# A change to a kernel

A Trainium2 kernel in raw Bass. Each change is traced through the code before it is run; then its result is given, and at the end why.

## The inputs

From the reference program:

~~~python
D_MODEL = 1024
BATCH = 1
SEQ = 2048
DEPTH = 1
GRID_W = 64
CTX_LEN = 256
MIX_W = D_MODEL
HEAD_DIM = 64
GDN_W = MIX_W // 2
HGRN_W = MIX_W - GDN_W
GDN_HEADS = GDN_W // HEAD_DIM
HGRN_HEADS = HGRN_W // HEAD_DIM
CONV_W = 3
CHUNK = 64
D_FF = 4 * D_MODEL
N_MOD = 6
EPS = 1e-6
LB_FLOOR = 1e-30
IN_SIZES = (3 * GDN_W, GDN_W, 4 * GDN_HEADS, HGRN_W, HGRN_W, HGRN_W, HGRN_W, HGRN_W)
N_IN = 4 * GDN_W + 4 * GDN_HEADS + 5 * HGRN_W
kernel_name = 'hybrid_gdn_hgrn2_prefix_dit'
_drawn_inputs = setup_inputs
def setup_inputs(seed: int = 0) -> dict:
    key = jax.random.key(seed)
    ks = jax.random.split(key, 20)
    nrm = lambda k, shape, s: jax.random.normal(k, shape, jnp.float32) * s
    x = nrm(ks[0], (BATCH, SEQ, D_MODEL), 1.0)
    c = nrm(ks[1], (BATCH, D_MODEL), 1.0)
    ctx = nrm(ks[2], (BATCH, CTX_LEN, D_MODEL), 1.0)
    c_ctx = nrm(ks[3], (D_MODEL,), 1.0)
    w_mod = nrm(ks[4], (DEPTH, D_MODEL, N_MOD * D_MODEL), D_MODEL ** -0.5)
    b_mod = nrm(ks[5], (DEPTH, N_MOD * D_MODEL), 0.02)
    norm1_g = 1.0 + nrm(ks[6], (DEPTH, D_MODEL), 0.05)
    norm2_g = 1.0 + nrm(ks[7], (DEPTH, D_MODEL), 0.05)
    w_in = nrm(ks[8], (DEPTH, D_MODEL, N_IN), D_MODEL ** -0.5)
    conv_w = nrm(ks[9], (DEPTH, CONV_W, 3 * GDN_W), CONV_W ** -0.5)
    a_log = jnp.log(jax.random.uniform(ks[10], (DEPTH, 2, GDN_HEADS), jnp.float32, 1.0, 16.0))
    dt_bias = jnp.log(jnp.expm1(jax.random.uniform(ks[11], (DEPTH, 2, GDN_HEADS), jnp.float32, 1e-3, 1e-1)))
    gdn_norm_g = 1.0 + nrm(ks[12], (DEPTH, HEAD_DIM), 0.05)
    hgrn_norm_g = 1.0 + nrm(ks[13], (DEPTH, HEAD_DIM), 0.05)
    lb_logits = nrm(ks[14], (DEPTH, 2, HGRN_W), 0.5)
    w_out = nrm(ks[15], (DEPTH, MIX_W, D_MODEL), MIX_W ** -0.5)
    w_mlp1 = nrm(ks[16], (DEPTH, D_MODEL, D_FF), D_MODEL ** -0.5)
    w_mlp2 = nrm(ks[17], (DEPTH, D_FF, D_MODEL), D_FF ** -0.5)
    final_g = 1.0 + nrm(ks[18], (D_MODEL,), 0.05)
    return {'x': x, 'c': c, 'ctx': ctx, 'c_ctx': c_ctx, 'w_mod': w_mod, 'b_mod': b_mod,
            'norm1_g': norm1_g, 'norm2_g': norm2_g, 'w_in': w_in, 'conv_w': conv_w,
            'a_log': a_log, 'dt_bias': dt_bias, 'gdn_norm_g': gdn_norm_g, 'hgrn_norm_g': hgrn_norm_g,
            'lb_logits': lb_logits, 'w_out': w_out, 'w_mlp1': w_mlp1, 'w_mlp2': w_mlp2, 'final_g': final_g}
def setup_inputs(seed=0):
    import zlib
    import numpy as np
    out = dict(_drawn_inputs(seed))
    spreads = {}
    factors = {'ctx': 6.992, 'c_ctx': 5.646, 'gdn_norm_g': 3.738, 'hgrn_norm_g': 4.815}
    for name, (base, spread) in spreads.items():
        noise = np.random.default_rng([zlib.crc32(name.encode()), seed]).standard_normal(out[name].shape)
        drawn = base * np.exp(spread * noise) if base else spread * noise
        out[name] = __import__('jax').numpy.asarray(drawn.astype(out[name].dtype))
    for name, factor in factors.items():
        out[name] = (out[name] * factor).astype(out[name].dtype)
    return out
~~~

## The kernel

This version passes the check below. Parts that the changes do not touch are left out, as marked.

~~~python
from contextlib import ExitStack
import numpy as np
import concourse.bass as bass
from concourse import mybir
from concourse.alu_op_type import AluOpType as ALU
F32 = mybir.dt.float32
F32R = mybir.dt.float32r
I32 = mybir.dt.int32
ACT = mybir.ActivationFunctionType
AX_X = mybir.AxisListType.X
ds = bass.ds
P = 128
D = 1024
KT = D // P
SEQ, CTX = 2048, 256
TOK = CTX + SEQ
HD = 64
HEADS = 8
PAIRS = HEADS // 2
GRID_W = 64
ROWS = SEQ // GRID_W
CH = 64
NCH = TOK // CH
CCH = CTX // CH
# ... lines 25 to 29 left out
TB = 512
# ... lines 31 to 33 left out
V_BMOD, V_G1, V_G2, V_GF, V_CONV, V_LB, V_GDN, V_HGRN, V_END = 0, 48, 56, 64, 72, 108, 116, 117, 118
# ... lines 35 to 38 left out
def constants():
# ... lines 40 to 46 left out
    u, w, back = r % CH, c % CH, c // CH == 1
# ... lines 48 to 50 left out
    for k, s in enumerate((2, 4, 8, 16, 32)):
        blk = u // (2 * s) == w // (2 * s)
# ... lines 53 to 64 left out
def prime(eng, *sems):
    for s in sems:
        eng.sem_inc(s, 1)
def phase_mod(nc, e):
    with ExitStack() as ctx:
        def sb(n, s, dt=F32):
            return ctx.enter_context(nc.sbuf_tensor(n, s, dt))
        def sem(n):
            return ctx.enter_context(nc.semaphore(n))
# ... lines 74 to 195 left out
def phase_norm(nc, e):
    with ExitStack() as ctx:
        def sb(n, s, dt=F32):
            return ctx.enter_context(nc.sbuf_tensor(n, s, dt))
        def sem(n):
            return ctx.enter_context(nc.semaphore(n))
# ... lines 202 to 204 left out
        rt = sb("n_rt", [P, TB])
# ... lines 206 to 209 left out
        sq_ready, sq_used, sum_ready = sem("n_sq_ready"), sem("n_sq_used"), sem("n_sum")
        root_ready, inv_ready, ht_ready, hi_ready, full_ready, lo_ready = (
# ... lines 212 to 217 left out
        with nc.Block() as block:
            @block.sync
            def _(sp):
                def one(b, i, n, g0, s0):
                    if i is not None:
                        sp.wait_ge(x_turned, b * KT)
                    src = e.ctx[0] if i is None else e.x[0][ds(i * TB, TB), :]
# ... lines 225 to 246 left out
            def _(act):
                prime(act, xt_out)
                def one(b, i, n, g0, s0):
# ... lines 250 to 255 left out
                    if i is not None:
                        act.wait_ge(xt_ready, (b + 1) * KT)
                        act.dma_start(e.xT[:, :, ds(i * TB, TB)].rearrange("k p t -> p k t"), xt[:, :, :]).then_inc(xt_out, 16)
# ... lines 259 to 261 left out
                    nc.scalar.activation(rt[:, 0:n], pq[:, 0:n], ACT.Sqrt, bias=e.eps[:, :], scale=1.0 / D).then_inc(root_ready, 1)
                    for k in range(KT):
                        act.wait_ge(ht_ready, b * KT + (k + 1))
                        off = 0 if i is None else i * TB + CTX
                        nc.scalar.activation(e.h_hi[:, k, ds(off, n)], ht[:, k % 2, 0:n], ACT.Identity,
                                             bias=e.mod[:, s0 + k:s0 + k + 1],
                                             scale=e.gain[:, g0 + k:g0 + k + 1]).then_inc(hi_ready, 1)
                blocks(act, one)
            @block.vector
            def _(dve):
                def one(b, i, n, g0, s0):
                    for k in range(KT):
# ... lines 274 to 276 left out
                        dve.tensor_tensor(sq[:, k % 2, 0:n], xt[:, k, 0:n], xt[:, k, 0:n], ALU.mult).then_inc(sq_ready, 1)
                    dve.wait_ge(root_ready, b + 1)
                    dve.reciprocal(rt[:, 0:n], rt[:, 0:n]).then_inc(inv_ready, 1)
                    dve.wait_ge(inv_ready, b + 1)
                    off = 0 if i is None else i * TB + CTX
                    def parts(k):
                        dve.wait_ge(hi_ready, b * KT + (k + 1))
                        dve.tensor_scalar(ht[:, k % 2, 0:n], ht[:, k % 2, 0:n], e.gain[:, g0 + k:g0 + k + 1],
                                          e.mod[:, s0 + k:s0 + k + 1], ALU.mult, ALU.add).then_inc(full_ready, 1)
                        dve.wait_ge(full_ready, b * KT + (k + 1))
                        dve.tensor_tensor(e.h_lo[:, k, ds(off, n)], ht[:, k % 2, 0:n],
                                          e.h_hi[:, k, ds(off, n)].bitcast(F32), ALU.subtract).then_inc(lo_ready, 1)
                    for k in range(KT):
                        if i is not None or k >= 2:
                            dve.wait_ge(lo_ready, b * KT + (k - 1))
                        dve.tensor_tensor(ht[:, k % 2, 0:n], xt[:, k, 0:n], rt[:, 0:n], ALU.mult).then_inc(ht_ready, 1)
                        if k:
                            parts(k - 1)
                    parts(KT - 1)
                blocks(dve, one)
KINDS = [("q", 0, True), ("k", 512, True), ("v", 1024, True), ("ga", 1536, False),
         ("hq", 2080, False), ("hff", 2592, True), ("hfb", 3104, True), ("hv", 3616, True), ("gb", 4128, False)]
AB_COL, AB_W = 2048, 4 * HEADS
TILES = 4
PW = TOK + 4
def phase_project(nc, e):
    with ExitStack() as ctx:
        def sb(n, s, dt=F32):
            return ctx.enter_context(nc.sbuf_tensor(n, s, dt))
        def sem(n):
            return ctx.enter_context(nc.semaphore(n))
# ... lines 308 to 315 stand in the diff
        pg = ctx.enter_context(nc.psum_tensor("p_pg", [P, 5, 512], F32))
        pn = ctx.enter_context(nc.psum_tensor("p_pn", [P, 3, 512], F32))
# ... lines 318 to 349 stand in the diff
                    b.mul += 2 * TILES
                b.acty += n * TILES
# ... lines 352 to 375 stand in the diff
        with nc.Block() as block:
            @block.sync
            def _(sp):
                sp.dma_start(raw[:, 0, :, 0:AB_W], win[:, :, AB_COL:AB_COL + AB_W]).then_inc(w_in[0], 16)
                sp.dma_start(raw[:, 1], win[:, :, 0:P]).then_inc(w_in[1], 16)
# ... lines 381 to 387 stand in the diff
                    if j == 0:
                        for d in range(2):
                            r = src[row + 8 * d:row + 8 * d + 8, 0:TOK]
# ... lines 391 to 408 stand in the diff
                            step = {"ga": 2 * P + AB_W, "gb": 0}.get(kind, 2 * P)
                            nxt = i * step + (col + (u + 2) * P) if step else col + (u + 2) * P
                            src = win[:, :, ds(nxt, P)]
# ... lines 412 to 428 stand in the diff
                        for j, (w, h) in enumerate(((whi, e.h_hi), (whi, e.h_lo), (wlo, e.h_hi))):
                            last = nc.tensor.matmul(pg[0:m, bank, 0:n], w[:, q, k, 0:m], h[:, k, hoff:hoff + n],
                                                    start=(k == 0 and j == 0), stop=(k == KT - 1 and j == 2))
                    last.then_inc(group_full, 1)
# ... lines 433 to 467 stand in the diff
                        act.wait_ge(group_full, groups)
                    nc.scalar.activation(whi[:, q, :, 0:m], raw[:, q, :, 0:m], ACT.Copy).then_inc(w_hi, 1)
                split(0, 16, None, AB_W)
# ... lines 471 to 486 stand in the diff
                    with act.Fori(0, TILES // 2) as i:
                        for u in range(2):
                            t = b.tile + u
                            q = (t + 1) % 2
# ... lines 491 to 564 stand in the diff
                dve.wait_ge(ab_d, 1)
                dve.wait_ge(ab_a, 8)
                dve.tensor_tensor(g, g, m, ALU.add).then_inc(ab_d, 1)
                dve.wait_ge(ab_d, 2)
                dve.tensor_scalar(g, g, e.nexpa[:, :], None, ALU.mult).then_inc(ab_d, 1)
                dve.wait_ge(ab_d, 3)
                dve.memset(m, 1.0).then_inc(ab_d, 1)
# ... lines 572 to 658 stand in the diff
    return n0 * per + c if i is None else i * per + (n0 * per + c)
def phase_gdn(nc, e):
    with nc.cleanup_on_exit(), ExitStack() as ctx:
        def sb(n, s, dt=F32):
            return ctx.enter_context(nc.sbuf_tensor(n, s, dt))
        def sem(n):
            return nc.alloc_semaphore(name=n)
        W = [2, PAIRS, CH]
        msk = sb("g_msk", [P, K_PAIR + 1 - K_INCL, P])
        rows = sb("g_rows", [72, 8, P])
        colq = sb("g_colq", [P, 5, NCH, 2, PAIRS])
        glq = sb("g_glq", [P, NCH, 2, 2, 2])
        kqa, kqvb = sb("g_kqa", [P, 2, 2, PAIRS, CH]), sb("g_kqvb", [P, 2, 3, PAIRS, CH])
        grow = sb("g_grow", [P, *W])
        cola, colb, glb = sb("g_cola", [P, 3, 2, PAIRS]), sb("g_colb", [P, 2, 2, PAIRS]), sb("g_glb", [P, 2, PAIRS])
        dd, ee, ei, c1, c1e, c2 = (sb("g_" + n, [P, *W]) for n in ("dd", "ee", "ei", "c1", "c1e", "c2"))
        nn, nn2, tt, tt2, ttb, am, amb = (sb("g_" + n, [P, *W]) for n in ("nn", "nn2", "tt", "tt2", "ttb", "am", "amb"))
# ... lines 676 to 698 left out
        def blocks(k):
            return msk[:, k - K_INCL:k - K_INCL + 2, :].rearrange("p (o k) (w t) -> p o (k w) t", o=1, t=CH).to_broadcast([P, *W])
        def col(t):
            return t.unsqueeze(3).to_broadcast([P, *W])
        def steps(eng, first, body):
            first()
            body(None, 0, True, False, True)
            with eng.Fori(0, NCH - 2) as i:
                body(i, 1, True, True, True)
            body(None, NCH - 1, True, True, False)
# ... lines 709 to 713 left out
        with nc.Block() as block:
            @block.sync
            def _(sp):
# ... lines 717 to 723 left out
                def load_kqa(i, n):
                    for g in range(2):
                        src = e.skqv[:, ds(chunks(i, n)[g], 1), 0:2 * PAIRS]
                        sp.dma_start(kqa[:, g].rearrange("p (c j) a t -> p c (j a t)", c=1),
                                     src.rearrange("p c j t -> p c (j t)")).then_inc(kqa_in, 16)
                def load_kqvb(i, n):
                    for g in range(2):
                        src = e.skqv[:, ds(chunks(i, n)[g], 1)]
                        sp.dma_start(kqvb[:, g].rearrange("p (c j) a t -> p c (j a t)", c=1),
                                     src.rearrange("p c j t -> p c (j t)")).then_inc(kqvb_in, 16)
                def store(i, m):
                    sp.wait_ge(o_ready, at(i, m, 1, 2))
                    for g in range(2):
                        sp.dma_start(e.so[g][ds(chunks(i, m)[g], 1)].rearrange("c p a d -> (c p) a d"), o[:, g]).then_inc(o_out, 16)
                def first():
                    j = 0
                    for src in (e.sgam, e.sbeta):
                        for d in range(2):
                            for a in range(2):
                                c0 = d * CCH + a * (NCH // 2)
# ... lines 744 to 1149 left out
def phase_hgrn_context(nc, e):
    with ExitStack() as ctx:
        def sb(n, s, dt=F32):
            return ctx.enter_context(nc.sbuf_tensor(n, s, dt))
        def sem(n):
            return ctx.enter_context(nc.semaphore(n))
# ... lines 1156 to 1220 left out
        def sb(n, s, dt=F32):
            return ctx.enter_context(nc.sbuf_tensor(n, s, dt))
        def sem(n):
            return nc.alloc_semaphore(name=n)
# ... lines 1225 to 1241 left out
        py = ctx.enter_context(nc.psum_tensor("b_py", [P, PAIRS, C2], F32))
# ... lines 1243 to 1647 left out
        def sb(n, s, dt=F32):
            return ctx.enter_context(nc.sbuf_tensor(n, s, dt))
        def sem(n):
            return ctx.enter_context(nc.semaphore(n))
# ... lines 1652 to 1654 left out
        o, sq, rt = (sb("s_" + n, [P, 2, PAIRS, C2]) for n in ("o", "sq", "rt"))
        yb, gb = sb("s_yb", [P, PAIRS, SEQ]), sb("s_gb", [P, PAIRS, SEQ])
        gate_in, gated, stored = sem("s_gate_in"), sem("s_gated"), sem("s_stored")
        ps = ctx.enter_context(nc.psum_tensor("s_ps", [P, 2, PAIRS, C2], F32))
        pn = ctx.enter_context(nc.psum_tensor("s_pn", [P, 2, PAIRS, C2], F32))
        load = [sem("s_load0"), sem("s_load1")]
        fwd, bwd, full, o_sum, squared, normed, root, inv, done = (
            sem("s_" + n) for n in ("fwd", "bwd", "full", "o", "sq", "nrm", "root", "inv", "done"))
# ... lines 1663 to 1690 left out
            def sums(pe, c):
                pe.wait_ge(squared, c + 1)
                if c >= 2:
                    pe.wait_ge(root, c - 1)
                nc.tensor.matmul(pn[:, c % 2], e.onebd, sq[:, c % 2], start=True, stop=True).then_inc(normed, 1)
# ... lines 1696 to 1759 left out
        def sb(n, s, dt=F32):
            return ctx.enter_context(nc.sbuf_tensor(n, s, dt))
        def sem(n):
            return ctx.enter_context(nc.semaphore(n))
# ... lines 1764 to 1766 left out
        ga, y = sb("y_ga", [P, 2, PAIRS, TB]), sb("y_y", [P, 2, PAIRS, TB])
# ... lines 1768 to 1770 left out
        added, squared, summed, root, inv, scaled, turned, gated = (
            sem("y_" + n) for n in ("add", "sq", "sum", "root", "inv", "scaled", "turned", "gated"))
# ... lines 1773 to 1840 left out
        def sb(n, s, dt=F32):
            return ctx.enter_context(nc.sbuf_tensor(n, s, dt))
        def sem(n):
            return ctx.enter_context(nc.semaphore("o_" + n))
# ... lines 1845 to 1847 left out
        raw = sb("o_raw", [P, 2, KT, P])
        w_hi, w_lo = sb("o_w_hi", [P, 2, KT, P], F32R), sb("o_w_lo", [P, 2, KT, P], F32R)
        ring = sb("o_ring", [P, 2, BT])
        tmp = sb("o_tmp", [P, 4, TB])
        rt = sb("o_rt", [P, H, TB])
        pg = ctx.enter_context(nc.psum_tensor("o_pg", [P, 4, TB], F32))
        pn = ctx.enter_context(nc.psum_tensor("o_pn", [P, H, TB], F32))
        pt = ctx.enter_context(nc.psum_tensor("o_pt", [P, 2, TB], F32))
        w_in, ring_in, out_st = ([sem(n + "0"), sem(n + "1")] for n in ("w_in", "ring_in", "out_st"))
# ... lines 1857 to 1859 left out
        sq_ready, sq_used, sq_summed, root, inv = sem("sq"), sem("sq_used"), sem("sq_summed"), sem("root"), sem("inv")
# ... lines 1861 to 1943 left out
                def sums(n):
                    for h in range(H):
                        pe.wait_ge(sq_used, n + 2 * KT - 1 + h)
                        nc.tensor.matmul(pn[:, h, :], e.ones, rt[:, h, :], start=True, stop=True).then_inc(sq_summed, 1)
# ... lines 1948 to 1996 left out
                def split(u, p, in_no):
                    act.wait_ge(w_in[p], in_no)
                    if not isinstance(u, int) or u >= 2:
                        act.wait_ge(product, 2 * u - 2)
                    nc.scalar.activation(w_hi[:, p], raw[:, p], ACT.Copy).then_inc(w_hi_ready, 1)
# ... lines 2002 to 2058 left out
                def split(u, p):
                    dve.wait_ge(w_hi_ready, u + 1)
                    dve.tensor_tensor(w_lo[:, p], raw[:, p], w_hi[:, p].bitcast(F32), ALU.subtract).then_inc(w_lo_ready, 1)
# ... lines 2062 to 2133 left out
    e.w_in, e.conv_w, e.a_log, e.dt_bias, e.lb_logits = (a[n] for n in ("w_in", "conv_w", "a_log", "dt_bias", "lb_logits"))
# ... lines 2135 to 2139 left out
        def sb(n, s, dt=F32):
            return ctx.enter_context(nc.sbuf_tensor(n, s, dt))
        e.xT = dram("xT", [KT, P, SEQ])
        e.skqv = dram("kqv", [P, NCH + CCH, 3 * PAIRS, CH])
        e.sga, e.sgb = dram("ga", [PAIRS, P, SEQ]), dram("gb", [PAIRS, P, SEQ])
        e.shq, e.shqr, e.shv = dram("hq", [PAIRS, P, SEQ]), dram("hqr", [PAIRS, P, SEQ]), dram("hv", [PAIRS, P, TOK])
        e.shf, e.shk = dram("hf", [HEADS, P, TOK]), dram("hk", [HEADS, P, TOK])
# ... lines 2147 to 2150 left out
        e.ident, e.ones, e.onebd = e.cst[:, K_ID, :], e.cst[:, K_ONE, :], e.cst[:, K_BD, :]
        e.cols, e.mod, e.gain = sb("cols", [P, V_END]), sb("mod", [P, 64]), sb("gain", [P, 24])
        e.lbf, e.onemlb = sb("lbf", [P, 8]), sb("onemlb", [P, 8])
        e.eps, e.eps64 = sb("eps", [P, 1]), sb("eps64", [P, 1])
        e.dtb, e.nexpa = sb("dtb", [AB_W, 1]), sb("nexpa", [AB_W, 1])
# ... lines 2156 to 2178 left out
~~~

## The check

Each version is built for the chip and then run in the instruction-level simulator with its race detector on. The run must end, and the outputs must be finite and agree with the reference within bounds. A version can fail by a data race, a semaphore race, a deadlock, NaN or inf, wrong values, a read of memory that it has not written, or a refusal by the build. The simulator fills memory that was never written with NaN and refuses most reads of bytes that still belong to an earlier tile.

## Change 1, to the kernel above

~~~diff
--- before.py
+++ after.py
@@ -308,8 +308,7 @@
         raw = sb("p_raw", [P, 2, KT, P])
         whi = sb("p_whi", [P, 2, KT, P], F32R)
         wlo = sb("p_wlo", [P, 2, KT, P], F32R)
-        prow = sb("p_row", [P, PW])
-        yrow = sb("p_y", [P, TOK])
+        yrow = [sb("p_y%d" % u, [P, TOK]) for u in range(2)]
         srow = sb("p_s", [P, TOK])
         rt = sb("p_rt", [P, 2, TB])
         par = sb("p_par", [P, 4])
@@ -318,32 +317,38 @@
         w_in = [sem("p_w_in0"), sem("p_w_in1")]
         w_hi, w_lo = sem("p_w_hi"), sem("p_w_lo")
         group_full, group_free = sem("p_full"), sem("p_free")
-        par_ready, conv_a, conv_done, y_ready, y_out = sem("p_par_ready"), sem("p_conv_a"), sem("p_conv"), sem("p_yr"), sem("p_yout")
+        par_ready, begun, conv_a = sem("p_par_ready"), sem("p_begun"), sem("p_conv_a")
+        y_ready = [sem("p_yr%d" % u) for u in range(2)]
+        y_out = [sem("p_yout%d" % u) for u in range(2)]
         act_y, sq_ready, ss_done, root_ready, inv_ready, mul_done = (
             sem("p_acty"), sem("p_sq"), sem("p_ss"), sem("p_root"), sem("p_inv"), sem("p_mul"))
+        ab_out = sem("p_ab_out")
         ab_a, ab_d = sem("p_ab_a"), sem("p_ab_d")
         win = e.w_in[0].rearrange("(k p) n -> p k n", p=P)
         def blocks_of(has_ctx):
             out = [(0, CTX, 0, 1, None)] if has_ctx else []
             return out + [(b + 1, TB, CTX + TB * b, CTX + 2 + TB * b, b) for b in range(NB)]
+        FULL = blocks_of(True)
+        QKV, QK = 3 * TILES, 2 * TILES
+        pgf = pg[:, :, :].rearrange("p b t -> p (b t)")
+        def group_no(m, j):
+            return 5 + 5 * m + j + 1
+        def bank_read(m, j):
+            return group_no(m, (0, 2, 3, 4, 4)[j])
+        def tap(m, w):
+            return e.cols[:, V_CONV + w * QKV + m:V_CONV + w * QKV + m + 1]
         class Count:
             pass
         def walk(one_kind):
             b = Count()
-            b.tile, b.group, b.out, b.ready, b.conv, b.ss, b.acty, b.par, b.mul = 1, 5, 16 * 6, 0, 0, 0, 0, 0, 0
-            for kind, col, has in KINDS:
+            b.tile, b.group, b.out, b.ready, b.acty, b.par, b.mul = 1 + QKV, 5 + 5 * QKV, 64 * QKV // 2, QKV // 2, 5 * QKV, 0, 5 * QK
+            for kind, col, has in KINDS[3:]:
                 one_kind(kind, col, has, b)
                 n = len(blocks_of(has))
                 b.tile += TILES
                 b.group += n * TILES
-                b.out += 16 * TILES * {"q": 4, "k": 4, "v": 4, "hq": 2, "hff": 4, "hfb": 4}.get(kind, 1)
-                b.ready += TILES
-                if kind in ("q", "k", "v"):
-                    b.conv += 5 * TILES
-                    b.par += TILES
-                if kind in ("q", "k"):
-                    b.ss += 5 * TILES
-                    b.mul += 5 * TILES
+                b.out += 16 * TILES // 2 * {"hq": 2, "hff": 4, "hfb": 4}.get(kind, 1)
+                b.ready += TILES // 2
                 if kind in ("hff", "hfb"):
                     b.par += TILES
                 if kind in ("hq", "hff", "hfb"):
@@ -352,24 +357,16 @@
             return b
         def dst_of(kind, i, u):
             t = i * 2 + u
-            if kind in ("q", "k", "v"):
-                out = []
-                for h in range(2):
-                    d = e.skqv[u * HD:(u + 1) * HD, :, ds(i * 2 + ("kqv".index(kind) * PAIRS + h), 1), :]
-                    d = d.rearrange("p c o t -> o p c t")
-                    r = yrow[h * HD:(h + 1) * HD, :].rearrange("p (c t) -> p c t", t=CH)
-                    out += [(d[:, :, 0:NCH], r), (d[:, :, NCH:NCH + CCH], r[:, 0:CCH])]
-                return out
             if kind in ("ga", "gb"):
                 s = e.sga if kind == "ga" else e.sgb
-                return [(s[ds(t, 1), :, :], yrow[:, 0:SEQ])]
+                return [(s[ds(t, 1), :, :], yrow[u][:, 0:SEQ])]
             if kind == "hq":
-                return [(e.shq[ds(t, 1), :, :], yrow[:, 0:SEQ]), (e.shqr[ds(t, 1), :, :], srow[:, 0:SEQ])]
+                return [(e.shq[ds(t, 1), :, :], yrow[u][:, 0:SEQ]), (e.shqr[ds(t, 1), :, :], srow[:, 0:SEQ])]
             if kind == "hv":
-                return [(e.shv[ds(t, 1), :, :], yrow[:, :])]
+                return [(e.shv[ds(t, 1), :, :], yrow[u][:, :])]
             d = 0 if kind == "hff" else 1
             out = []
-            for s, row in ((e.shf, yrow), (e.shk, srow)):
+            for s, row in ((e.shf, yrow[u]), (e.shk, srow)):
                 for h in range(2):
                     out.append((s[ds(t * 2 + h, 1), d * HD:(d + 1) * HD, :], row[h * HD:(h + 1) * HD, :]))
             return out
@@ -381,7 +378,7 @@
                 sp.wait_ge(w_lo, 1)
                 sp.dma_start(raw[:, 0], win[:, :, P:2 * P]).then_inc(w_in[0], 16)
                 sp.wait_ge(ab_a, 5)
-                for j, (row, src) in enumerate(((16, yrow), (0, yrow), (8, prow))):
+                for j, (row, src) in enumerate(((16, yrow[0]), (0, yrow[0]), (8, yrow[1]))):
                     if j:
                         sp.wait_ge(ab_d, 3 + 3 * j)
                     r = src[row:row + (16 if j == 0 else 8), 0:TOK]
@@ -391,18 +388,33 @@
                             dst = e.sbeta[d].rearrange("c h t -> h c t")
                             rc = r.rearrange("h (c t) -> h c t", t=CH)
                             if d == 0:
-                                sp.dma_start(dst[:, 0:NCH], rc).then_inc(y_out, 16)
+                                sp.dma_start(dst[:, 0:NCH], rc).then_inc(ab_out, 16)
                             else:
-                                sp.dma_start(dst[:, CCH:NCH], rc[:, CCH:NCH]).then_inc(y_out, 16)
-                                sp.dma_start(dst[:, NCH:NCH + CCH], rc[:, 0:CCH]).then_inc(y_out, 16)
+                                sp.dma_start(dst[:, CCH:NCH], rc[:, CCH:NCH]).then_inc(ab_out, 16)
+                                sp.dma_start(dst[:, NCH:NCH + CCH], rc[:, 0:CCH]).then_inc(ab_out, 16)
                     else:
                         dst = e.sgam[j - 1].rearrange("c h t -> h c t")
                         rc = r.rearrange("h (c t) -> h c t", t=CH)
                         if j == 1:
-                            sp.dma_start(dst[:, 0:NCH], rc).then_inc(y_out, 16)
+                            sp.dma_start(dst[:, 0:NCH], rc).then_inc(ab_out, 16)
                         else:
-                            sp.dma_start(dst[:, CCH:NCH], rc[:, CCH:NCH]).then_inc(y_out, 16)
-                            sp.dma_start(dst[:, NCH:NCH + CCH], rc[:, 0:CCH]).then_inc(y_out, 16)
+                            sp.dma_start(dst[:, CCH:NCH], rc[:, CCH:NCH]).then_inc(ab_out, 16)
+                            sp.dma_start(dst[:, NCH:NCH + CCH], rc[:, 0:CCH]).then_inc(ab_out, 16)
+                def store(m):
+                    y = yrow[m % 2]
+                    sp.wait_ge(y_ready[m % 2], m // 2 + 1)
+                    k, t = divmod(m, TILES)
+                    for h in range(2):
+                        d = e.skqv[t % 2 * HD:(t % 2 + 1) * HD, :, t // 2 * 2 + (1, 0, 2)[k] * PAIRS + h, :]
+                        r = y[h * HD:(h + 1) * HD, :].rearrange("p (c t) -> p c t", t=CH)
+                        sp.dma_start(d[:, 0:NCH, :], r).then_inc(y_out[m % 2], 16)
+                        sp.dma_start(d[:, NCH:NCH + CCH, :], r[:, 0:CCH]).then_inc(y_out[m % 2], 16)
+                for m in range(QKV):
+                    sp.wait_ge(w_lo, m + 2)
+                    sp.dma_start(raw[:, (m + 1) % 2], win[:, :, (m + 2) * P:(m + 3) * P]).then_inc(w_in[(m + 1) % 2], 16)
+                    if m:
+                        store(m - 1)
+                store(QKV - 1)
                 def one_kind(kind, col, has, b):
                     with sp.Fori(0, TILES // 2) as i:
                         for u in range(2):
@@ -412,17 +424,16 @@
                             sp.wait_ge(w_lo, i * 2 + (b.tile + u + 1))
                             q = (b.tile + u) % 2
                             sp.dma_start(raw[:, q], src).then_inc(w_in[q], 16)
-                            sp.wait_ge(y_ready, i * 2 + (b.ready + u + 1))
+                            sp.wait_ge(y_ready[u], i + (b.ready + 1))
                             for dst, src in dst_of(kind, i, u):
-                                sp.dma_start(dst.rearrange("o p c t -> (o p) c t" if kind in ("q", "k", "v") else "o p t -> (o p) t"),
-                                             src).then_inc(y_out, 16)
+                                sp.dma_start(dst.rearrange("o p t -> (o p) t"), src).then_inc(y_out[u], 16)
                 last = walk(one_kind)
-                sp.wait_ge(y_out, last.out)
+                for u in range(2):
+                    sp.wait_ge(y_out[u], last.out)
                 sp.wait_ge(w_in[0], 16 * 20)
                 sp.wait_ge(w_in[1], 16 * 19)
             @block.tensor
             def _(pe):
-                prime(pe, ss_done)
                 def group(q, blk, m):
                     bank, n, hoff, _, _ = blk
                     for k in range(KT):
@@ -433,35 +444,41 @@
                 pe.wait_ge(w_lo, 1)
                 for blk in blocks_of(True):
                     group(0, blk, AB_W)
+                def sums(m, j):
+                    s = 5 * m + j
+                    pe.wait_ge(sq_ready, s + 1)
+                    if s >= 3:
+                        pe.wait_ge(root_ready, s - 2)
+                    _, w, at, _, _ = FULL[j]
+                    nc.tensor.matmul(pn[:, s % 3, 0:w], e.onebd, srow[:, at:at + w], start=True, stop=True).then_inc(ss_done, 1)
+                for m in range(QKV):
+                    pe.wait_ge(w_lo, m + 2)
+                    for j, blk in enumerate(FULL):
+                        pe.wait_ge(group_free, bank_read(m - 1, j) if m else j + 1)
+                        group((m + 1) % 2, blk, P)
+                        if j == 0 and 1 <= m <= QK:
+                            sums(m - 1, 3)
+                        if j == 1 and 1 <= m <= QK:
+                            sums(m - 1, 4)
+                        if j == 1 and m < QK:
+                            sums(m, 0)
+                        if j == 3 and m < QK:
+                            sums(m, 1)
+                        if j == 4 and m < QK:
+                            sums(m, 2)
                 def one_kind(kind, col, has, b):
                     bl = blocks_of(has)
                     n = len(bl)
-                    def sums(i, u, j):
-                        s = b.ss + 5 * u + j
-                        pe.wait_ge(sq_ready, i * 10 + (s + 1))
-                        pe.wait_ge(root_ready, i * 10 + (1 + (b.ss + 5 * u if j < 3 else s - 2)))
-                        w = bl[j][1]
-                        at = bl[j][2]
-                        nc.tensor.matmul(pn[:, j % 3, 0:w], e.onebd, srow[:, at:at + w],
-                                         start=True, stop=True).then_inc(ss_done, 1)
+                    late = 1 if kind == "ga" else 0
                     with pe.Fori(0, TILES // 2) as i:
                         for u in range(2):
                             pe.wait_ge(w_lo, i * 2 + (b.tile + u + 1))
                             for j, blk in enumerate(bl):
-                                pe.wait_ge(group_free, i * (2 * n) + (b.group + u * n + j - n + 1))
+                                pe.wait_ge(group_free, i * (2 * n) + (b.group + u * n + j - n + 1 + (late if j < 3 else 0)))
                                 group((b.tile + u) % 2, blk, P)
-                                if kind in ("q", "k") and j >= 2:
-                                    if j == 2:
-                                        sums(i, u, 0)
-                                    else:
-                                        sums(i, u, j - 2)
-                            if kind in ("q", "k"):
-                                sums(i, u, 3)
-                                sums(i, u, 4)
                 walk(one_kind)
             @block.scalar
             def _(act):
-                prime(act, root_ready)
                 def split(q, n_in, groups, m=P):
                     act.wait_ge(w_in[q], n_in)
                     if groups is not None:
@@ -471,16 +488,69 @@
                 split(1, 16, None)
                 for j, (bank, n, hoff, _, _) in enumerate(blocks_of(True)):
                     act.wait_ge(group_full, j + 1)
-                    nc.scalar.activation(prow[0:AB_W, hoff:hoff + n], pg[0:AB_W, bank, 0:n], ACT.Identity, bias=e.dtb[:, :])
-                    nc.scalar.activation(yrow[0:AB_W, hoff:hoff + n], pg[0:AB_W, bank, 0:n], ACT.Sigmoid).then_inc(group_free, 1)
+                    nc.scalar.activation(yrow[1][0:AB_W, hoff:hoff + n], pg[0:AB_W, bank, 0:n], ACT.Identity, bias=e.dtb[:, :])
+                    nc.scalar.activation(yrow[0][0:AB_W, hoff:hoff + n], pg[0:AB_W, bank, 0:n], ACT.Sigmoid).then_inc(group_free, 1)
                 act.wait_ge(group_free, 5)
                 act.sem_inc(ab_a, 5)
                 z = srow[0:AB_W, :]
-                nc.scalar.activation(z, prow[0:AB_W, 0:TOK], ACT.Abs).then_inc(ab_a, 1)
+                nc.scalar.activation(z, yrow[1][0:AB_W, :], ACT.Abs).then_inc(ab_a, 1)
                 act.wait_ge(ab_a, 6)
                 nc.scalar.activation(z, z, ACT.Exp, scale=-1.0).then_inc(ab_a, 1)
                 act.wait_ge(ab_a, 7)
                 nc.scalar.activation(z, z, ACT.Ln, bias=e.ones[0:AB_W, 0:1]).then_inc(ab_a, 1)
+                def begin(m, j):
+                    bank, w, at, _, _ = FULL[j]
+                    act.wait_ge(group_full, group_no(m, j))
+                    if j == 0:
+                        if m < 2:
+                            act.wait_ge(ab_out, 16 * 6)
+                        else:
+                            act.wait_ge(y_out[m % 2], 64 * (m // 2))
+                    nc.scalar.activation(yrow[m % 2][:, at:at + w], pg[:, bank, 0:w], ACT.Copy, scale=tap(m, 1)).then_inc(begun, 1)
+                def silu(m, j):
+                    _, w, at, _, _ = FULL[j]
+                    y = yrow[m % 2][:, at:at + w]
+                    act.wait_ge(group_free, group_no(m, j))
+                    nc.scalar.activation(y, y, ACT.Silu).then_inc(act_y, 1)
+                    if m < QK:
+                        act.wait_ge(act_y, 5 * m + j + 1)
+                        if m:
+                            act.wait_ge(ss_done, 5 * (m - 1) + j + 1)
+                        nc.scalar.activation(srow[:, at:at + w], y, ACT.Square).then_inc(sq_ready, 1)
+                def root(m, j):
+                    s = 5 * m + j
+                    w = FULL[j][1]
+                    act.wait_ge(ss_done, s + 1)
+                    if s >= 2:
+                        act.wait_ge(mul_done, s - 1)
+                    f = float(HD) if m < TILES else 1.0
+                    nc.scalar.activation(rt[:, s % 2, 0:w], pn[:, s % 3, 0:w], ACT.Sqrt,
+                                         bias=(e.eps64 if m < TILES else e.eps)[:, :], scale=f).then_inc(root_ready, 1)
+                for m in range(QKV):
+                    split(m % 2, 16 * ((m + 2) // 2 + 1), group_no(m, 0) - 1)
+                    begin(m, 0)
+                    if 1 <= m <= QK:
+                        root(m - 1, 3)
+                    silu(m, 0)
+                    begin(m, 1)
+                    if 1 <= m <= QK:
+                        root(m - 1, 4)
+                    if m < QK:
+                        root(m, 0)
+                    begin(m, 2)
+                    silu(m, 1)
+                    begin(m, 3)
+                    silu(m, 2)
+                    if m < QK:
+                        root(m, 1)
+                    begin(m, 4)
+                    if m < QK:
+                        root(m, 2)
+                    silu(m, 3)
+                    silu(m, 4)
+                    if m >= QK:
+                        act.wait_ge(act_y, 5 * m + 5)
+                        act.sem_inc(y_ready[m % 2], 1)
                 def one_kind(kind, col, has, b):
                     bl = blocks_of(has)
                     n = len(bl)
@@ -491,74 +561,45 @@
                             split(q, i * 16 + 16 * ((t + 1) // 2 + 1), i * (2 * n) + (b.group + u * n))
                             def full(j):
                                 act.wait_ge(group_full, i * (2 * n) + (b.group + u * n + j + 1))
-                            def silu(j):
-                                _, w, at, _, _ = bl[j]
-                                act.wait_ge(conv_done, i * 10 + (b.conv + 5 * u + j + 1 + 1))
-                                nc.scalar.activation(yrow[:, at:at + w], yrow[:, at:at + w], ACT.Silu).then_inc(act_y, 1)
-                            if kind in ("q", "k", "v"):
-                                for j, (bank, w, _, off, _) in enumerate(bl):
-                                    full(j)
-                                    if j == 0:
-                                        if b.conv or u:
-                                            act.wait_ge(conv_done, i * 10 + (b.conv + 5 * u + 1))
-                                        else:
-                                            act.wait_ge(conv_done, i * 10 + 1)
-                                            act.wait_ge(ab_d, 10)
-                                    nc.scalar.activation(prow[:, off:off + w], pg[:, bank, 0:w], ACT.Copy).then_inc(group_free, 1)
-                                    if j >= 2:
-                                        silu(j - 2)
-                                silu(3)
-                                silu(4)
-                            if kind in ("q", "k"):
-                                for j, (_, w, _, _, _) in enumerate(bl):
-                                    s = b.ss + 5 * u + j
-                                    act.wait_ge(ss_done, i * 10 + (s + 1 + 1))
-                                    act.wait_ge(mul_done, i * 10 + (1 + max(b.mul + 5 * u + j - 1, b.mul)))
-                                    f = float(HD) if kind == "q" else 1.0
-                                    nc.scalar.activation(rt[:, (5 * u + j) % 2, 0:w], pn[:, j % 3, 0:w], ACT.Sqrt,
-                                                         bias=(e.eps64 if kind == "q" else e.eps)[:, :], scale=f).then_inc(root_ready, 1)
-                            if kind not in ("q", "k", "v"):
-                                for j, (bank, w, at, _, lat) in enumerate(bl):
-                                    full(j)
-                                    if j == 0:
-                                        per = 16 * {"hq": 2, "hff": 4, "hfb": 4}.get(kind, 1)
-                                        act.wait_ge(y_out, i * (2 * per) + (b.out + u * per))
-                                    src = pg[:, bank, 0:w]
-                                    base = 0 if has else CTX
-                                    if lat is not None and kind in ("hq", "hff", "hfb", "hv"):
-                                        src = src.rearrange("p (r c) -> p r c", c=GRID_W)
-                                        def put(row, back=kind == "hfb"):
-                                            v = row[:, CTX - base:CTX - base + SEQ]
-                                            v = (v[:, ::-1] if back else v).rearrange("p (c r) -> p r c", r=ROWS)
-                                            return v[:, lat * (TB // GRID_W):(lat + 1) * (TB // GRID_W), :]
-                                    else:
-                                        def put(row):
-                                            return row[:, at - base:at - base + w]
-                                    f = {"ga": ACT.Silu, "hq": ACT.Silu, "hv": ACT.Copy}.get(kind, ACT.Sigmoid)
-                                    last = nc.scalar.activation(put(yrow), src, f)
-                                    if kind in ("hff", "hfb"):
-                                        last = nc.scalar.activation(put(srow), src, ACT.Sigmoid, scale=-1.0)
-                                    if kind == "hq":
-                                        last = nc.scalar.activation(put(srow, True), src, f)
-                                    last.then_inc(group_free, 1)
-                                act.wait_ge(group_free, i * (2 * n) + (b.group + (u + 1) * n))
-                                act.sem_inc(act_y, n)
-                                if kind in ("ga", "hv", "gb"):
-                                    act.sem_inc(y_ready, 1)
-                            elif kind == "v":
-                                act.wait_ge(act_y, i * 10 + (b.acty + 5 * u + 5))
-                                act.sem_inc(y_ready, 1)
+                            for j, (bank, w, at, _, lat) in enumerate(bl):
+                                full(j)
+                                if j == 0:
+                                    per = 16 * {"hq": 2, "hff": 4, "hfb": 4}.get(kind, 1)
+                                    act.wait_ge(y_out[u], i * per + b.out)
+                                    if kind in ("hq", "hff", "hfb"):
+                                        act.wait_ge(y_out[1 - u], i * per + (b.out + u * per))
+                                src = pg[:, bank, 0:w]
+                                base = 0 if has else CTX
+                                if lat is not None and kind in ("hq", "hff", "hfb", "hv"):
+                                    src = src.rearrange("p (r c) -> p r c", c=GRID_W)
+                                    def put(row, back=kind == "hfb"):
+                                        v = row[:, CTX - base:CTX - base + SEQ]
+                                        v = (v[:, ::-1] if back else v).rearrange("p (c r) -> p r c", r=ROWS)
+                                        return v[:, lat * (TB // GRID_W):(lat + 1) * (TB // GRID_W), :]
+                                else:
+                                    def put(row):
+                                        return row[:, at - base:at - base + w]
+                                f = {"ga": ACT.Silu, "hq": ACT.Silu, "hv": ACT.Copy}.get(kind, ACT.Sigmoid)
+                                last = nc.scalar.activation(put(yrow[u]), src, f)
+                                if kind in ("hff", "hfb"):
+                                    last = nc.scalar.activation(put(srow), src, ACT.Sigmoid, scale=-1.0)
+                                if kind == "hq":
+                                    last = nc.scalar.activation(put(srow, True), src, f)
+                                last.then_inc(group_free, 1)
+                            act.wait_ge(group_free, i * (2 * n) + (b.group + (u + 1) * n))
+                            act.sem_inc(act_y, n)
+                            if kind in ("ga", "hv", "gb"):
+                                act.sem_inc(y_ready[u], 1)
                 walk(one_kind)
             @block.vector
             def _(dve):
-                prime(dve, conv_done, mul_done)
                 def split(q, n, m=P):
                     dve.wait_ge(w_hi, n)
                     dve.tensor_tensor(wlo[:, q, :, 0:m], raw[:, q, :, 0:m], whi[:, q, :, 0:m].bitcast(F32),
                                       ALU.subtract).then_inc(w_lo, 1)
                 split(0, 1, AB_W)
                 split(1, 2)
-                g = prow[0:AB_W, 0:TOK]
+                g = yrow[1][0:AB_W, :]
                 m = srow[0:AB_W, :]
                 dve.wait_ge(ab_a, 6)
                 dve.tensor_scalar(g, g, 0.0, None, ALU.max).then_inc(ab_d, 1)
@@ -572,87 +613,74 @@
                 dve.wait_ge(ab_d, 4)
                 dve.memset(m[:, 0:TOK:CH], 0.0).then_inc(ab_d, 1)
                 dve.wait_ge(ab_d, 5)
-                dve.wait_ge(y_out, 16 * 3)
-                dve.tensor_tensor_scan(yrow[0:AB_W, :], m, g, 0.0, ALU.mult, ALU.add).then_inc(ab_d, 1)
+                dve.wait_ge(ab_out, 16 * 3)
+                dve.tensor_tensor_scan(yrow[0][0:AB_W, :], m, g, 0.0, ALU.mult, ALU.add).then_inc(ab_d, 1)
                 dve.wait_ge(ab_d, 6)
                 dve.memset(m[:, 0:TOK:CH], 1.0).then_inc(ab_d, 1)
                 dve.memset(m[:, CH - 1:TOK:CH], 0.0).then_inc(ab_d, 1)
                 dve.wait_ge(ab_d, 8)
                 dve.tensor_tensor_scan(g[:, ::-1], m[:, ::-1], g[:, ::-1], 0.0, ALU.mult, ALU.add).then_inc(ab_d, 1)
-                dve.wait_ge(y_out, 16 * 6)
-                for at in (0, CTX + 1, PW - 2):
-                    last = dve.memset(prow[:, at:at + 1], 0.0)
-                last.then_inc(ab_d, 1)
+                def conv(m, j):
+                    _, w, at, _, _ = FULL[j]
+                    y, s = yrow[m % 2], 5 * m + j
+                    c = j * TB
+                    lo, hi = (1 if j < 2 else 0), (w - 1 if j in (0, 4) else w)
+                    dve.wait_ge(begun, s + 1)
+                    dve.scalar_tensor_tensor(y[:, at + lo:at + w], pgf[:, c + lo - 1:c + w - 1], tap(m, 0), y[:, at + lo:at + w],
+                                             ALU.mult, ALU.add).then_inc(conv_a, 1)
+                    dve.wait_ge(conv_a, s + 1)
+                    if 1 <= j < 4:
+                        dve.wait_ge(begun, s + 2)
+                    dve.scalar_tensor_tensor(y[:, at:at + hi], pgf[:, c + 1:c + 1 + hi], tap(m, 2), y[:, at:at + hi],
+                                             ALU.mult, ALU.add).then_inc(group_free, 1)
+                def norm(m, j):
+                    _, w, at, _, _ = FULL[j]
+                    y, s = yrow[m % 2][:, at:at + w], 5 * m + j
+                    r = rt[:, s % 2, 0:w]
+                    dve.wait_ge(root_ready, s + 1)
+                    dve.reciprocal(r, r).then_inc(inv_ready, 1)
+                    dve.wait_ge(inv_ready, s + 1)
+                    dve.tensor_tensor(y, y, r, ALU.mult).then_inc(mul_done, 1)
+                for m in range(QKV):
+                    split(m % 2, m + 3)
+                    conv(m, 0)
+                    if 1 <= m <= QK:
+                        norm(m - 1, 3)
+                        norm(m - 1, 4)
+                        dve.wait_ge(mul_done, 5 * m)
+                        dve.sem_inc(y_ready[(m - 1) % 2], 1)
+                    if m < QK:
+                        norm(m, 0)
+                    conv(m, 1)
+                    conv(m, 2)
+                    if m < QK:
+                        norm(m, 1)
+                    conv(m, 3)
+                    conv(m, 4)
+                    if m < QK:
+                        norm(m, 2)
                 def one_kind(kind, col, has, b):
-                    bl = blocks_of(has)
-                    n = len(bl)
                     with dve.Fori(0, TILES // 2) as i:
                         for u in range(2):
                             t = b.tile + u
                             split((t + 1) % 2, i * 2 + (t + 2))
                             tile = i * 2 + u
-                            if kind in ("q", "k", "v"):
-                                c0 = V_CONV + 4 * "qkv".index(kind)
-                                if b.conv or u:
-                                    dve.wait_ge(conv_done, i * 10 + (b.conv + 5 * u + 1))
-                                cw = e.cols[:, V_CONV:V_CONV + 36].rearrange("p (w t) -> p w t", w=3)
-                                dve.tensor_copy(par[:, 0:3].rearrange("p (w o) -> p w o", o=1),
-                                                cw[:, :, ds(tile + (c0 - V_CONV), 1)]).then_inc(par_ready, 1)
-                                dve.wait_ge(par_ready, i * 2 + (b.par + u + 1))
-                                dve.wait_ge(y_out, i * 128 + (b.out + 64 * u))
-                                def conv(j):
-                                    _, w, at, off, _ = bl[j]
-                                    last_needed = j + 1 if j in (1, 2, 3) else j
-                                    dve.wait_ge(group_free, i * (2 * n) + (b.group + u * n + last_needed + 1))
-                                    k = 2 * (b.conv + 5 * u + j)
-                                    y = yrow[:, at:at + w]
-                                    dve.tensor_scalar(y, prow[:, off:off + w], par[:, 1:2], None, ALU.mult).then_inc(conv_a, 1)
-                                    dve.wait_ge(conv_a, i * 20 + (k + 1))
-                                    dve.scalar_tensor_tensor(y, prow[:, off - 1:off - 1 + w], par[:, 0:1], y, ALU.mult, ALU.add).then_inc(conv_a, 1)
-                                    dve.wait_ge(conv_a, i * 20 + (k + 2))
-                                    dve.scalar_tensor_tensor(y, prow[:, off + 1:off + 1 + w], par[:, 2:3], y, ALU.mult, ALU.add).then_inc(conv_done, 1)
-                                def square(j):
-                                    _, w, at, _, _ = bl[j]
-                                    dve.wait_ge(act_y, i * 10 + (b.acty + 5 * u + j + 1))
-                                    if b.ss or u:
-                                        dve.wait_ge(ss_done, i * 10 + (b.ss + 5 * u - 5 + j + 1 + 1))
-                                    else:
-                                        dve.wait_ge(ss_done, i * 10 + 1)
-                                    dve.tensor_tensor(srow[:, at:at + w], yrow[:, at:at + w], yrow[:, at:at + w], ALU.mult).then_inc(sq_ready, 1)
-                                for j in range(5):
-                                    conv(j)
-                                    if kind != "v" and j:
-                                        square(j - 1)
-                                if kind != "v":
-                                    square(4)
-                                    for j, (_, w, at, _, _) in enumerate(bl):
-                                        s = b.ss + 5 * u + j
-                                        r = rt[:, (5 * u + j) % 2, 0:w]
-                                        dve.wait_ge(root_ready, i * 10 + (s + 1 + 1))
-                                        dve.reciprocal(r, r).then_inc(inv_ready, 1)
-                                        dve.wait_ge(inv_ready, i * 10 + (s + 1))
-                                        last = dve.tensor_tensor(yrow[:, at:at + w], yrow[:, at:at + w], r, ALU.mult)
-                                        last.then_inc(mul_done, 1)
-                                    dve.wait_ge(mul_done, i * 10 + (b.ss + 5 * u + 5 + 1))
-                                    dve.sem_inc(y_ready, 1)
                             if kind in ("hff", "hfb"):
                                 c0 = 4 * (kind == "hfb")
-                                per = 64
-                                dve.wait_ge(y_out, i * (2 * per) + (b.out + u * per))
                                 dve.tensor_copy(par[:, 0:1], e.onemlb[:, ds(tile + c0, 1)])
                                 dve.tensor_copy(par[:, 1:2], e.lbf[:, ds(tile + c0, 1)]).then_inc(par_ready, 1)
                                 dve.wait_ge(par_ready, i * 2 + (b.par + u + 1))
                                 dve.wait_ge(act_y, i * 10 + (b.acty + 5 * u + 5))
-                                dve.tensor_scalar(yrow[:, :], yrow[:, :], par[:, 0:1], par[:, 1:2], ALU.mult, ALU.add).then_inc(mul_done, 1)
+                                dve.tensor_scalar(yrow[u][:, :], yrow[u][:, :], par[:, 0:1], par[:, 1:2], ALU.mult, ALU.add).then_inc(mul_done, 1)
                                 dve.tensor_scalar(srow[:, :], srow[:, :], par[:, 0:1], None, ALU.mult).then_inc(mul_done, 1)
-                                dve.wait_ge(mul_done, i * 4 + (b.mul + 2 * u + 2 + 1))
-                                dve.sem_inc(y_ready, 1)
+                                dve.wait_ge(mul_done, i * 4 + (b.mul + 2 * u + 2))
+                                dve.sem_inc(y_ready[u], 1)
                             if kind == "hq":
                                 dve.wait_ge(act_y, i * 8 + (b.acty + 4 * u + 4))
-                                for row in (yrow, srow):
+                                for row in (yrow[u], srow):
                                     dve.tensor_scalar(row[:, 0:SEQ], row[:, 0:SEQ], float(HD) ** -0.5, None, ALU.mult).then_inc(mul_done, 1)
-                                dve.wait_ge(mul_done, i * 4 + (b.mul + 2 * u + 2 + 1))
-                                dve.sem_inc(y_ready, 1)
+                                dve.wait_ge(mul_done, i * 4 + (b.mul + 2 * u + 2))
+                                dve.sem_inc(y_ready[u], 1)
                 walk(one_kind)
 Q_GAM, Q_CN, Q_BETA, Q_KDEC, Q_EG = range(5)
 def at(i, n0, per, c):
~~~

### Trace

**Step 1. The hunks in order.**
- Buffers: `prow` goes, and `yrow` becomes two `[P, TOK]` rows. 9232 bytes leave and 9216 arrive per partition.
- Semaphores: `conv_done` goes. `begun`, `ab_out`, and per-slot `y_ready[2]` and `y_out[2]` arrive. All `prime` calls here go.
- Helpers: `FULL`, `pgf` (five banks flattened), `group_no`, `bank_read`, `tap`. `walk` now covers `KINDS[3:]` from new bases.
- sync: beta and gamma stores count on `ab_out`; q/k/v become 12 unrolled tiles with `store(m)`.
- tensor: `sums` is interleaved with the next tile's groups, and `late` is added for `ga`.
- scalar: `begin` (centre tap from PSUM), `silu` plus `Square`, `root`.
- vector: `conv` reads its outer taps from PSUM; `norm` is delayed. Later kinds use `yrow[u]`.

**Step 2. Tap geometry.** `FULL` is bank 0 with w=256 at 0, then banks 1 to 4 with w=512 at 256, 768, 1280, 1792.
- j=0: the left tap reads `pgf[0:255]` into y[1:256]; the right tap reads 1..255 into y[0:255]. Columns 256..511 of bank 0, which no q/k/v group writes, stay unread.
- j=1: c=512, lo=1, so the left tap reads 512..1022. The right tap reads 513..1024, whose last element is in bank 2.
- j=2: left reads 1023..1534 (banks 1, 2); right reads 1025..1536 (banks 2, 3).
- j=4: hi=511, so the right tap reads 2049..2559, the end of the tensor.

Zero padding at both sequence edges is reproduced by omission. `tap(m, w)` gives column V_CONV+12w+m, the same as the old view's column 4*kind+tile.

**Step 3. Operand legality.** Each `scalar_tensor_tensor` has one PSUM tensor and one SBUF tensor plus an SBUF `[P,1]` scalar. The Trainium skill's PSUM page allows VectorE one PSUM tensor input, and its advanced page says trn2 can read several banks in one instruction. `ACT.Copy` with `scale=tap(m, 1)` uses a per-partition pointer scale, which the ScalarE affine takes.

**Step 4. Can PE overwrite a bank that a neighbour's tap still needs?** Conv (m,j) raises `group_free` to 6+5m+j. Last readers: bank 0 conv 0, bank 1 conv 2, bank 2 conv 3, banks 3 and 4 conv 4. `bank_read` maps (0,2,3,4,4), an exact match. For m=0, PE waits for j+1, the a/b readers. The first tap is complete too, since `dve.wait_ge(conv_a, s + 1)` precedes the incrementing tap.

Entering `ga` (b.group=65, n=4), j=0..3 wait for 63, 64, 65, 65. Banks 1 to 4 need conv(11,2)=63, conv(11,3)=64, 65, 65. Equal. On the next tile j=2 waits for 69, which ACT reaches from groups already issued. Entering `hff` (97, n=5), bank 1 waits for 94, its last reader.

**Step 5. Do ACT and DVE meet in one bank?** The right tap of conv j=1..3 touches bank j+1, which `begin(m, j+1)` reads. `if 1 <= j < 4: dve.wait_ge(begun, s + 2)` puts it after that read. Left taps touch only banks j-1 and j, both begun. When `begin(m,3)` runs beside conv(m,2)'s left tap, the banks are 3 against 1 and 2. No overlap.

**Step 6. Weights.** Tile t=m+1 sits in slot t%2. At m, ACT splits tile m+2 in slot m%2, waiting for 16*((m+2)//2+1): m=0 gives 32, m=1 gives 32, m=2 gives 48, matching the loads. It also waits `group_full` 5+5m, so tile m's matmuls are done. DVE waits `w_hi` m+3. SP at m=11 loads columns 1664:1792, the second `ga` tile; m=10 loaded 1536. `b.tile`=13 continues this.

**Step 7. The a/b stage in the shared rows.** `ab_out` is 48 after three beta stores, and later stores wait `ab_d` 6 and 9. The DVE increments end at 9 with the reversed scan: max 1, add 2, mult 3, memsets 4 and 5, scan 6, memsets 7 and 8, scan 9. `act.wait_ge(ab_out, 16 * 6)` therefore also orders DVE's last use of `srow` and `yrow[1]` before `begin(0,0)` and the first `Square`. The removed pad memsets and the `ab_d` 10 wait guarded only `prow`.

**Step 8. Row reuse and stores.** `begin(m,0)` for m≥2 waits `y_out[m%2]` ≥ 64*(m//2); four DMAs per tile make that every earlier store of that row. m=11 waits for 320, five stores. After six each, the total 384 equals 64*QKV//2. Destination index `t//2*2 + (1,0,2)[k]*4 + h` puts q in group 1, k in 0, v in 2, as "kqv" did.

**Step 9. Squares, sums, roots.**
- `Square(m,j)` overwrites `srow` after `ss_done` 5(m-1)+j+1, i.e. sums(m-1,j).
- `sums` s uses pn slot s%3 after `root_ready` s-2, i.e. root s-3.
- Root s uses rt slot s%2 after `mul_done` s-1, i.e. norm s-2.
- `norm` writes y only after the root, which follows the Square that read y.

With `prime` gone, every wait is the plain count.

**Step 10. Is there a cycle?**
- m=0: conv0 → silu0; PE groups 0 and 1 → sums(0,0) → root(0,0) → begin2; DVE norm0 → conv1 (needs begin2) → silu1. Begin3 → conv2 → silu2. PE sums(0,1) after group 3 → root1 → norm1; begin4 → conv3. Group 4 → sums(0,2) → root2.
- m=1: group 0 needs conv(0,0); sums(0,3) needs root_ready 1. ACT begin(1,0), root 3, silu(1,0) needs conv(1,0), which DVE issues before norm 3. Root 4 needs sums(0,4) after group(1,1), then root 5 needs `mul_done` 4, norm 3. All are reachable.
- m=8 finishes tile 7's sums, roots and norms. SP loads tile m+3 before blocking on store(m-1), so the next split is fed.

**Step 11. Semaphores with two incrementers.** `group_free` passes from ACT (5) to DVE through `begun`, and back after silu(11,4) waits for 65. `y_ready[1]` passes from DVE (m=7, issued before conv(8,1)) to ACT (m=9), which has waited on later convs. `y_ready[0]` likewise. Among later kinds, `act_y` or `y_out` orders each handover.

**Step 12. Later kinds.** `srow` is single. For hq/hff/hfb, u=0 waits `y_out[1]` ≥ i*per+b.out and u=1 waits `y_out[0]` ≥ i*per+b.out+per: the preceding tile each time. `mul_done` starts at 40, `act_y` at 60, `y_ready` at 6 each, all equal to actual totals. The DVE `y_out` wait removed in hff/hfb is covered by ACT's wait before `act_y`; `par` is reused only after `mul_done`.

**Step 13. Weighing.** No fault was found. The riskiest access is the right tap's one-element read into bank j+1, closed by `dve.wait_ge(begun, s + 2)` against ACT and by `bank_read` with `late` against PE. A small residue is the builder's view of the bank-crossing operand. The forecast is that it passes.

Verdict before the run: it passes the check (chance of passing: 88 in 100).

### Result

The version passed the check. It also gave the right result on a Trainium2 chip.

## Why change 1 passed

A near version failed with a data race:

~~~text
PsumBankConflict: PSUM bank conflict (core 0): DVE READ(p_pg) and the earlier Activation READ(p_pg) both use PSUM bank 2, partitions 0-31, and nothing orders them: the earlier instruction is Activation instruction #114 and engine DVE is only synchronized with Activation instructions through #113.
Prior Instruction I-4673 : ACT Activation wait:S[p_full]>=8 out=[dt.float32@p_y0_set+768:[[2304, 128], [1, 512]]] in=[dt.float32@p_pg_set+1024:[[2560, 128], [1, 512]], 0, dt.float32@cols_set+84:[[118, 128], [1, 1]], 0] func=ActivationFunctionType.Copy  update:S[p_begun]++1
[cut]
~~~

From that version to this one:

~~~diff
--- before.py
+++ after.py
@@ -627,8 +627,9 @@
                     lo, hi = (1 if j < 2 else 0), (w - 1 if j in (0, 4) else w)
                     dve.wait_ge(begun, s + 1)
-                    dve.wait_ge(group_full, group_no(m, j + 1 if 1 <= j < 4 else j))
                     dve.scalar_tensor_tensor(y[:, at + lo:at + w], pgf[:, c + lo - 1:c + w - 1], tap(m, 0), y[:, at + lo:at + w],
                                              ALU.mult, ALU.add).then_inc(conv_a, 1)
                     dve.wait_ge(conv_a, s + 1)
+                    if 1 <= j < 4:
+                        dve.wait_ge(begun, s + 2)
                     dve.scalar_tensor_tensor(y[:, at:at + hi], pgf[:, c + 1:c + 1 + hi], tap(m, 2), y[:, at:at + hi],
                                              ALU.mult, ALU.add).then_inc(group_free, 1)
~~~

The rows lost their padded copy, so `conv` takes its outer taps directly from PSUM. For `1 <= j < 4` the right tap reads `pgf[:, c + 1:c + 1 + hi]`, whose last element lies in bank j+1. ACT's `begin(m, j + 1)` reads that bank for its centre tap. The PSUM page makes two engines reading one bank and quadrant at once a collision, so two reads also need an order. `dve.wait_ge(begun, s + 2)` supplies it.

The near version had `dve.wait_ge(group_full, group_no(m, j + 1 if 1 <= j < 4 else j))` instead. That proves that PE filled the next bank, and says nothing of ACT's read. Its message names an Activation with `wait:S[p_full]>=8`, input at element 1024 (bank 2), output `p_y0` at 768: this is `begin(0, 2)`, as group_no(0,2)=8. The DVE instruction is not printed; likely it is the right tap of conv(0,1), which reads 513..1024. DVE was synchronized only through Activation #113, likely root(0,0), whose `root_ready` norm(0,0) awaits. In the passing version that tap waits for `begun` 3, which is begin(0,2)'s increment. The same wait implies that the bank is filled, since `begin` first waits on `group_full`.

The trace in hindsight. The forecast was right. Step 5 decided it: it named the read of bank j+1 beside `begin(m, j+1)` and closed it with `dve.wait_ge(begun, s + 2)`, exactly the line that the near version lacks. Step 4 closed the PE side: recounted, `ga` waits 63, 64, 65, 65 and the first `hff` tile's bank 1 waits 94. Step 10's order holds: conv(0,1) needs begin(0,2), which ACT issues before silu(0,1), so the new wait makes no cycle. The result settles the doubt left in step 13 about the builder and the bank-crossing operand: it builds, and the chip gives the right result.

To carry over. When an elementwise read on one engine is moved onto PSUM with a shifted window, list every bank that its first and last elements touch, and find for each a wait on the other engine's read of that bank; a wait on the matmul that filled it does not order two readers.
